# A change to a kernel

A Trainium2 kernel in Tile. Each change is traced through the code before it is run; then its result is given, and at the end why.

## The inputs

From the reference program:

~~~python
D_MODEL = 1024
BATCH = 1
SEQ = 256
DEPTH = 2
PLE_DIM = 256
N_HEADS = 16
HEAD_DIM = 64
ATT_DIM = N_HEADS * HEAD_DIM
NSA_KV_HEADS = 4
NSA_KV_DIM = NSA_KV_HEADS * HEAD_DIM
CMP_BLOCK = 32
CMP_STRIDE = 16
CMP_HIDDEN = 256
SEL_BLOCK = 64
SEL_TOPN = 16
WINDOW = 512
NSA_Q_BLOCK = 64
NSA_PROJ = ATT_DIM + 6 * NSA_KV_DIM + 3 * N_HEADS
MOBA_KV_HEADS = 4
MOBA_KV_DIM = MOBA_KV_HEADS * HEAD_DIM
MOBA_BLOCK = 256
MOBA_TOPK = 3
MOBA_Q_BLOCK = 16
N_GROUPS = 4
EXPERTS_PER_GROUP = 8
N_EXPERTS = N_GROUPS * EXPERTS_PER_GROUP
TOPK_IN_GROUP = 2
D_EXPERT = 128
NORM_EPS = 1e-6
FORCED_SCORE = 1e9
DEPTH_2 = 1
D_MIX = D_MODEL
D_POOL = D_MIX // 2
D_ATTN = D_MIX - D_POOL
POOL_WINDOWS = (2, 4, 8, 16)
N_POOL_GROUPS = len(POOL_WINDOWS)
POOL_GROUP_DIM = D_POOL // N_POOL_GROUPS
N_HEADS_2 = D_ATTN // HEAD_DIM
DILATION_PAIRS = ((128, 1), (512, 4), (2048, 16))
Q_BLOCK = 128
D_PROJ_IN = D_POOL + 3 * D_ATTN
D_FF = 2816
N_MOD = 9
EPS = 1e-6
_drawn_inputs = setup_inputs
def setup_inputs(seed=0):
    out = dict(first_inputs(seed))
    for name, value in second_inputs(seed + 1).items():
        if name != "x":
            out[name + "_2"] = value
    return out
def setup_inputs(seed=0):
    import zlib
    import numpy as np
    out = dict(_drawn_inputs(seed))
    spreads = {}
    factors = {'ln_ple': 2.721,
     'a_ck_pos': 4.009,
     'k_norm_shared': 3.111,
     'b_q_norm': 2.934,
     'moe_b_expert': 3.181,
     'b_ada_2': 4.014,
     'g_ffn1_2': 8.0,
     'g_mix_2': 6.733,
     'pool_scale_2': 8.0,
     'g_ffn2_2': 8.0}
    for name, (base, spread) in spreads.items():
        noise = np.random.default_rng([zlib.crc32(name.encode()), seed]).standard_normal(out[name].shape)
        drawn = base * np.exp(spread * noise) if base else spread * noise
        out[name] = jnp.asarray(drawn.astype(out[name].dtype))
    for name, factor in factors.items():
        out[name] = (out[name] * factor).astype(out[name].dtype)
    return out
~~~

## The kernel

This version passes the check below. Parts that the changes do not touch are left out, as marked.

~~~python
from contextlib import ExitStack
import numpy as np
import concourse.bass as bass
import concourse.tile as tile
from concourse import mybir
F32 = mybir.dt.float32
F32R = mybir.dt.float32r
BF16 = mybir.dt.bfloat16
I32 = mybir.dt.int32
AF = mybir.ActivationFunctionType
OP = mybir.AluOpType
AX = mybir.AxisListType
P = 128
T = 256
D = 1024
KT = 8
# ... lines 17 to 21 left out
class Packed:
    def __init__(self):
        self.at, self.n, self.parts = {}, 0, []
    def add(self, name, a):
        a = np.ascontiguousarray(a, dtype=np.float32).reshape(P, -1)
        self.at[name] = (self.n, a.shape[1])
        self.n += a.shape[1]
        self.parts.append(a)
    def array(self):
        return np.ascontiguousarray(np.concatenate(self.parts, axis=1))
# ... lines 32 to 38 stand in the diff
    n = np.arange(32)[None]
    t = np.arange(T).reshape(2, P)
    d_c = t[:, :, None] - (16 * n[None] + 31)
    d_c = np.where((d_c >= 0) & (n[None] < 15), -d_c, -BIG)
    c.add("dist_c", d_c.transpose(1, 0, 2))
    c.add("valid", (t >= 31).astype(np.float32).T)
# ... lines 45 to 51 stand in the diff
    half = (np.arange(P) // 64)[:, None]
    inv = (np.float64(0.125) / slopes).astype(np.float32)
    c.add("qsc", inv[2 * np.arange(8)[None] + half])
    slopes2 = (2.0 ** (-np.arange(1.0, 9.0))).astype(np.float32)
    inv2 = (0.125 / slopes2).astype(np.float32)
    c.add("qsc2", inv2[2 * np.arange(4)[None] + half])
    mult = ((dist <= 128).astype(np.float32) + (dist % 4 == 0) + (dist % 16 == 0)) * (dist >= 0)
    m.add("dist2", np.where(mult > 0, -dist, -BIG))
    m.add("mult", mult)
    t0 = np.arange(T)
    band = np.zeros((T, 4, T), np.float32)
    for g, w in enumerate((2, 4, 8, 16)):
# ... lines 64 to 66 left out
    m.add("tri", (q < np.arange(P)[None]).astype(np.float32))
    m.add("band", np.concatenate([band[:P].reshape(P, -1), band[P:, :, P:].reshape(P, -1)], axis=1))
    return c, m, slopes, slopes2
def columns(v):
    return np.asarray(v, np.float32).reshape(KT, P).T
def moving_units(w, widths, step=4):
    out, n0 = [], 0
    for width in widths:
        for k0 in range(0, w.shape[0] // P, step):
            b = w[k0 * P:(k0 + step) * P, n0:n0 + width].reshape(-1, P, width)
            out.append(np.ascontiguousarray(b.transpose(1, 0, 2)).ravel())
        n0 += width
    return np.concatenate(out)
def ffn_units(wg, wu, wd):
# ... lines 81 to 87 left out
def lay_out(inp):
    a = {k: np.asarray(v) for k, v in inp.items()}
    c, m, _, _ = shape_constants()
# ... lines 91 to 114 left out
    cols = np.r_[1024:2304, 2560:2608, 2304:2560, 0:1024]
    gu = np.stack([a["moe_w_gate"], a["moe_w_up"]], axis=2).reshape(16, 4, 2, 4, 2, P, P)
# ... lines 117 to 119 left out
    arrays = {
        "x": a["x"][0], "consts": c.array(), "mixc": m.array(), "small": s.array(), "rows": rows, "bias": bias,
        "w_a_in": moving_units(np.ascontiguousarray(w_in[:, cols]), Z_WIDTHS),
        "w_cmp": np.concatenate([moving_units(a[n][0], [256], 8) for n in ("a_ck_w1", "a_cv_w1")]),
# ... lines 124 to 127 left out
        "moe_gu": np.ascontiguousarray(gu), "moe_dn": np.ascontiguousarray(dn),
        "w_gate": np.concatenate([moving_units(a["ple_w_gate"][i], [512, 512]) for i in range(2)]),
        "w_proj": np.concatenate([moving_units(a["ple_w_proj"][i], [D], 2) for i in range(2)]),
# ... lines 131 to 135 left out
        "w_m_out": moving_units(a["w_out_2"][0], [512, 512]),
        "pT": np.ascontiguousarray(a["p"][:, 0].transpose(0, 2, 1)).reshape(2, 2, P, T),
        "b_ada": np.ascontiguousarray(a["b_ada_2"][0]),
    }
    return arrays, c.at, m.at, s.at
class Block:
    def __init__(self, ctx, tc, A, out, c_at, m_at, s_at, dbg=None):
        self.tc, self.nc, self.A, self.out = tc, tc.nc, A, out
        self.c_at, self.m_at, self.s_at, self.dbg = c_at, m_at, s_at, dbg or {}
# ... lines 145 to 151 stand in the diff
        self.wk = pool("work", 2)
        self.st = pool("stat", 2)
        self.pa = pool("pa", 4, space=bass.MemoryType.PSUM)
        self.pb = pool("pb", 4, space=bass.MemoryType.PSUM)
        self.dram = pool("dram", 2, space=bass.MemoryType.DRAM)
        self.flip = 0
    def dump(self, name, ap):
        if name in self.dbg:
            self.nc.gpsimd.dma_start(self.dbg[name], ap)
    def e(self, shape, dtype=F32):
        t = self.ep.tile(shape, dtype, tag="e", name="e")
        return t
    def w4(self, shape, dtype=F32):
        t = self.w4p.tile(shape, dtype, tag="w4", name="w4")
        return t
    def stat(self, shape, tag, dtype=F32, bufs=None):
        t = self.st.tile(shape, dtype, tag=tag, name=tag, bufs=bufs)
        return t
    def psa(self, shape):
        t = self.pa.tile(shape, F32, tag="a", name="a")
        return t
    def psb(self, shape):
        t = self.pb.tile(shape, F32, tag="b", name="b")
        return t
    def c(self, name, lo=0, hi=None):
        o, n = self.c_at[name]
        return self.consts[:, o + lo:o + (n if hi is None else hi)]
    def s(self, name, lo=0, hi=None):
        o, n = self.s_at[name]
        return self.small[:, o + lo:o + (n if hi is None else hi)]
    def copy(self, out, in_, scale=None):
        self.flip ^= 1
        if scale is not None and self.flip:
            self.nc.scalar.activation(out, in_, AF.Identity, scale=scale)
        elif scale is not None:
            self.nc.vector.tensor_scalar(out, in_, scale, None, op0=OP.mult)
        elif self.flip:
            self.nc.scalar.activation(out, in_, AF.Copy)
        else:
            self.nc.vector.tensor_copy(out, in_)
    def unit(self, name, off, n):
        src = self.A[name]
        r = self.raw.tile([P, 2048], F32, tag="raw", name="raw")
        self.nc.sync.dma_start(r[:, :n], bass.AP(tensor=src.tensor, offset=src.offset + off, ap=[[n, P], [1, n]]))
        return r
    def halves(self, raw, n, k):
        nc = self.nc
        m = n // 2
        for i in range(2):
            hi = self.split_p.tile([P, 1024], F32R, tag="hi", name="hi")
            lo = self.split_p.tile([P, 1024], F32R, tag="lo", name="lo")
# ... lines 203 to 206 left out
    def parts(self, hi, lo, src):
        self.nc.scalar.activation(hi, src, AF.Copy)
        self.nc.vector.tensor_tensor(lo, src, hi, op=OP.subtract)
# ... lines 210 to 223 left out
        for _ in range(3):
# ... lines 225 to 227 left out
    def rstd(self):
        nc = self.nc
        ss = self.stat([P, 2, 2], "ss")
        for half in range(2):
            for t in range(2):
                junk = self.w4([P, 512])
                nc.scalar.activation(junk, self.h[:, t, half * 512:(half + 1) * 512], AF.Square,
                                     accum_out=ss[:, t, half:half + 1])
# ... lines 236 to 242 left out
        ps = self.psb([P, 2, T])
# ... lines 244 to 248 left out
    def gained_T(self, gains):
        nc = self.nc
        outs = [(self.e([P, KT, T], F32R), self.e([P, KT, T], F32R)) for _ in gains]
        for k in range(KT // 2):
            ps = self.transposed(self.h, k)
            for g, (hi, lo) in zip(gains, outs):
                for j in range(2):
                    kk = 2 * k + j
# ... lines 257 to 260 left out
    def modulated_T(self, gain, shift, fill):
# ... lines 262 to 264 left out
        hi, lo = self.e([P, KT, T], F32R), self.e([P, KT, T], F32R)
        ps = [self.transposed(self.h, k) for k in range(2)]
# ... lines 267 to 269 left out
        rb = self.wk.tile([P, T], F32, tag="xn", name="rbc", bufs=4)
        nc.vector.tensor_copy(rb, pr)
        for k in range(KT // 2):
            if k >= 2:
                ps.append(self.transposed(self.h, k))
            for j in range(2):
                kk = 2 * k + j
                f = self.wk.tile([P, T], F32, tag="xn", name="xn", bufs=4)
# ... lines 278 to 281 left out
    def dense(self, x, name, widths, put, off=0, K=KT):
        for ci, w in enumerate(widths):
            ps = [self.psa([P, 512]) for _ in range(2)]
            for u in range(K // 4):
                raw = self.unit(name, off, 4 * w)
                off += 4 * P * w
                for k0, hi, lo in self.halves(raw, 4 * w, 4):
                    for kk in range(2):
                        k = 4 * u + k0 + kk
                        for t in range(2):
                            sl = slice(t * P, (t + 1) * P)
# ... lines 293 to 297 left out
    def dense_T(self, x, name, n, put, off):
        ps = [self.psb([P, 2, T]) for _ in range(2)]
        for u in range(2):
            raw = self.unit(name, off, 4 * n * P)
            off += 4 * P * n * P
            for k0, hi, lo in self.halves(raw, 4 * n * P, 4):
                for f in range(n):
                    for kk in range(2):
                        k = 4 * u + k0 + kk
                        sl = slice(f * P, (f + 1) * P)
# ... lines 308 to 312 left out
    def add_h(self, ci, t, ps):
        sl = slice(ci * 512, ci * 512 + 512)
# ... lines 315 to 328 left out
        self.nc.vector.tensor_scalar(qg, sc, gain, None, op0=OP.mult)
# ... lines 330 to 345 left out
    def k_T(self, br, k, gain):
# ... lines 347 to 349 left out
        kd = self.w4([P, 2, 4, 2, 64])
        for t in range(2):
            for hf in range(2):
                nc.vector.tensor_tensor(kd[:, t, :, hf], heads[t], r[:, 4 * t:4 * t + 4, None].to_broadcast([P, 4, 64]),
                                        op=OP.mult)
        kdf = kd.rearrange("p t g h d -> p t (g h d)")
        for i in range(2):
            self.put_k(4 * br + 2 * i, self.transposed(kdf, i), gain)
    def put_k(self, idx, ps, gain):
        nc = self.nc
        for hf, eng in ((0, "s"), (1, "v")):
            sl = slice(64 * hf, 64 * hf + 64)
            dst = self.KB[idx // 4][sl, idx % 4:idx % 4 + 2, hf, :]
            if gain is None:
                self.copy(dst, ps[sl])
            elif eng == "s":
                nc.scalar.activation(dst, ps[sl], AF.Identity, scale=gain[sl])
            else:
                nc.vector.tensor_scalar(dst, ps[sl], gain[sl], None, op0=OP.mult)
    def softmax_T(self, j, kb, QT, slopes, dist, mult, gate):
        nc = self.nc
        s0 = self.psa([P, 2, P])
        nc.tensor.matmul(s0, QT[:, j, 0:P], kb[:, :, 0:P], start=True, stop=True)
        s1 = self.psa([P, 2, T])
        nc.tensor.matmul(s1, QT[:, j, P:T], kb, start=True, stop=True)
# ... lines 375 to 382 stand in the diff
        den = self.stat([P, 4], "den")
        for i, (p, s, a, b) in enumerate(blocks):
            if mult is None:
                nc.scalar.activation(p, p, AF.Exp, bias=m[:, i:i + 1], scale=-1.0, accum_out=den[:, i:i + 1])
            else:
                nc.scalar.activation(p, p, AF.Exp, bias=m[:, i:i + 1], scale=-1.0)
                nc.vector.tensor_tensor_reduce(out=p, in0=p, in1=mult[:, a:b], scale=1.0, scalar=0.0,
                                               op0=OP.mult, op1=OP.add, accum_out=den[:, i:i + 1])
        w = self.stat([P, 4], "w")
        nc.vector.tensor_scalar(den, den, 1e-30, None, op0=OP.max)
        nc.vector.reciprocal(w, den)
        if gate is not None:
            nc.vector.tensor_tensor(w.rearrange("p (t h) -> p t h", t=2), w.rearrange("p (t h) -> p t h", t=2),
                                    gate, op=OP.mult)
        for i, (p, s, a, b) in enumerate(blocks):
            nc.vector.tensor_scalar(p, p, w[:, i:i + 1], None, op0=OP.mult)
        pT = self.pp_p.tile([P, 2, 3 * P], F32, tag="pT", name="pT")
        for hh in range(2):
            ps = self.psb([P, 3 * P])
            nc.tensor.transpose(ps[:, 0:P], p0[:, hh], self.ident)
            nc.tensor.transpose(ps[:, P:2 * P], p1[:, hh, 0:P], self.ident)
            nc.tensor.transpose(ps[:, 2 * P:], p1[:, hh, P:T], self.ident)
            nc.scalar.activation(pT[:, hh], ps, AF.Copy)
        return pT
    def attend(self, oT, pT, v, start, stop):
        mm = self.nc.tensor.matmul
        for hh in range(2):
            mm(oT[64 * hh:64 * hh + 64, :], v(0, hh), pT[:, hh, 0:T], start=start, stop=False)
        for hh in range(2):
            mm(oT[64 * hh:64 * hh + 64, P:T], v(1, hh), pT[:, hh, T:], start=False, stop=stop)
    def compress(self, two):
# ... lines 414 to 417 left out
        for i in range(2):
# ... lines 419 to 434 left out
            for u in range(2):
                raw = self.unit("w_cmp", (2 * i + u) * P * 2048, 2048)
# ... lines 437 to 440 left out
        x2 = self.wk.tile([P, T], F32, tag="xn", name="x2", bufs=4)
# ... lines 442 to 444 left out
        nc.scalar.activation(x2, x2, AF.Tanh, scale=float(np.sqrt(2.0 / np.pi)))
        nc.vector.scalar_tensor_tensor(x2, x2, 1.0, hid, op0=OP.add, op1=OP.mult)
        ps = self.psb([P, 2, P])
# ... lines 448 to 453 left out
        for f in range(2):
            nc.scalar.activation(hk[:, f, :, 0:16], ps[:, f, 0:64].rearrange("p (g n) -> p g n", g=4), AF.Copy,
                                 scale=0.5)
# ... lines 457 to 463 left out
        pv = self.psb([P, 4, 64])
# ... lines 465 to 471 left out
        nc.scalar.activation(junk, pk, AF.Square, accum_out=ss)
# ... lines 473 to 475 left out
        kd = self.wk.tile([P, 2, 64], F32, tag="xn", name="kd", bufs=4)
        for hf in range(2):
            nc.vector.tensor_scalar(kd[:, hf], pk, r, None, op0=OP.mult)
        ps = self.psb([P, 4, 32])
        nc.tensor.transpose(ps.rearrange("p g n -> p (g n)"), kd.rearrange("p h d -> p (h d)"), self.ident)
        for hf in range(2):
            sl = slice(64 * hf, 64 * hf + 64)
            nc.vector.tensor_scalar(self.KC[sl, :, hf], ps[sl], self.s("a_k_norm0")[sl], None, op0=OP.mult)
    def compressed_softmax(self, c, QT, gates, PC):
        nc = self.nc
        pT = self.psb([P, 2, T])
        full = [P, 8, 32]
# ... lines 488 to 492 left out
            p = self.wk.tile(full, F32, tag="xn", name="pc", bufs=4)
# ... lines 494 to 511 left out
    def nsa(self):
# ... lines 513 to 543 left out
        QT = self.e([P, 8, T])
        PC = self.e([P, 4, T])
        aT = None
        def pair(j):
            g = j // 2
            oT = self.psb([P, T])
            for br in range(2):
                pT = self.softmax_T(j, self.KB[br][:, g], QT, self.slopes, self.c("dist"), None,
# ... lines 552 to 571 left out
    def moba(self):
# ... lines 573 to 583 left out
        QT = self.e([P, 8, T])
        off = 0
        for c in range(2):
            q = self.w4([P, 2, 512])
            off = self.dense(xq, "w_b_q", [512], lambda ci, t, ps: self.copy(q[:, t], ps, r[:, t:t + 1]), off)
            self.q_T(QT, c, q, qg)
        aT = (self.e([P, KT, T], F32R), self.e([P, KT, T], F32R))
        for j in range(8):
            g = j // 2
            oT = self.psb([P, T])
            pT = self.softmax_T(j, self.KB[0][:, g], QT, self.slopes, self.c("dist"), None, None)
            self.attend(oT, pT, lambda t, hh: V[:, t, 64 * g:64 * g + 64], True, True)
            self.parts(aT[0][:, j], aT[1][:, j], oT)
            self.fill("moba", j)
            if j == 6:
                self.pp = self.project(1)
        self.dense(aT, "w_b_out", [512, 512], self.add_h)
    def route(self, i, xT, r):
        nc = self.nc
        if i == 0:
            self.tri = self.cp.tile([P, P], BF16, name="tri")
            tri = self.wk.tile([P, P], F32, tag="xn", name="tri_f", bufs=4)
            o, n = self.m_at["tri"]
            nc.gpsimd.dma_start(tri, self.A["mixc"][:, o:o + n])
            nc.vector.tensor_copy(self.tri, tri)
            self.eoff = self.cp.tile([P, 32], BF16, name="eoff")
            nc.vector.tensor_copy(self.eoff, self.c("eoff"))
        bias = self.wk.tile([P, 36], F32, tag="rb", name="rb", bufs=1)
# ... lines 612 to 626 stand in the diff
        gm = self.stat([P, 2], "gm", bufs=1)
        nc.vector.tensor_reduce(gm, lg, axis=AX.X, op=OP.max)
        eq = self.stat([P, 2, 4], "geq", bufs=1)
        nc.vector.tensor_tensor(eq, lg, gm[:, :, None].to_broadcast([P, 2, 4]), op=OP.is_equal)
        nc.vector.tensor_tensor(eq, eq, self.c("rev4")[:, None, :].to_broadcast([P, 2, 4]), op=OP.mult)
        gf = self.stat([P, 2], "gf", bufs=1)
        nc.vector.tensor_reduce(gf, eq, axis=AX.X, op=OP.max)
        nc.vector.tensor_tensor(eq, eq, gf[:, :, None].to_broadcast([P, 2, 4]), op=OP.not_equal)
        le = self.stat([P, 2, 4, 8], "le", bufs=1)
        nc.vector.scalar_tensor_tensor(le, eq[:, :, :, None].to_broadcast([P, 2, 4, 8]), -3e38,
                                       L[:, :, 4:36].rearrange("p t (g e) -> p t g e", g=4), op0=OP.mult, op1=OP.add)
        top = self.stat([P, 2, 8], "top", bufs=1)
        ix = self.stat([P, 2, 8], "ix", mybir.dt.uint32, bufs=1)
        for t in range(2):
            lt = le[:, t].rearrange("p g e -> p (g e)")
            nc.vector.max(top[:, t], lt)
            nc.vector.max_index(ix[:, t], top[:, t], lt)
# ... lines 644 to 646 left out
        nc.vector.tensor_tensor(OH, self.c("iota", 0, 32)[:, None, None, :].to_broadcast([P, 2, 2, 32]),
                                fx[:, :, :, None].to_broadcast([P, 2, 2, 32]), op=OP.is_equal)
        Mb = self.stat([P, 2, 32], "Mb", BF16, bufs=1)
        nc.vector.tensor_tensor(Mb, OH[:, :, 0], OH[:, :, 1], op=OP.add)
        pr = self.psb([P, 2, 32])
        for t in range(2):
            nc.tensor.matmul(pr[:, t], self.ones_b, self.eoff, start=True, stop=False)
            if t:
                nc.tensor.matmul(pr[:, 1], self.ones_b, Mb[:, 0], start=False, stop=False)
# ... lines 656 to 658 left out
        slot = self.stat([P, 2, 2], "slot", bufs=1)
        nc.vector.tensor_reduce(slot, tmp, axis=AX.X, op=OP.add)
        over = self.stat([P, 2, 2], "over", bufs=1)
        nc.vector.scalar_tensor_tensor(over, fx, -float(CAP), slot, op0=OP.mult, op1=OP.add)
        nc.vector.tensor_scalar(over, over, CAP - 0.5, None, op0=OP.is_ge)
        nc.vector.scalar_tensor_tensor(slot, over, 1e6, slot, op0=OP.mult, op1=OP.add)
        return OH, Mb, slot, over, L, gm, top
    def route_rest(self, i, Mb, L, gm, top):
        nc = self.nc
        eg = self.stat([P, 2, 4], "eg", bufs=1)
        nc.vector.tensor_tensor(eg, L[:, :, 0:4], gm[:, :, None].to_broadcast([P, 2, 4]), op=OP.subtract)
        nc.scalar.activation(eg, eg, AF.Exp)
        gw = self.stat([P, 2], "gw", bufs=1)
        nc.vector.tensor_reduce(gw, eg, axis=AX.X, op=OP.add)
        w = self.cp.tile([P, 2, 2], F32, name=f"moe_w{i}")
        ex = self.stat([P, 2], "ex", bufs=1)
        nc.vector.tensor_tensor(ex, top[:, :, 1], top[:, :, 0], op=OP.subtract)
        nc.scalar.activation(ex, ex, AF.Exp)
        den = self.stat([P, 2], "dn", bufs=1)
        nc.vector.scalar_tensor_tensor(den, ex, 1.0, gw, op0=OP.add, op1=OP.mult)
        nc.vector.reciprocal(w[:, :, 0], den)
        nc.vector.tensor_tensor(w[:, :, 1], w[:, :, 0], ex, op=OP.mult)
        pc = self.psb([P, 32])
        for t in range(2):
            nc.tensor.matmul(pc, self.ones_b, Mb[:, t], start=(t == 0), stop=(t == 1))
        full = self.stat([P, 32], "full", bufs=1)
        nc.vector.tensor_scalar(full, pc, CAP + 0.5, None, op0=OP.is_ge)
        n_full = self.stat([P, 1], "nfull", bufs=1)
        nc.vector.tensor_reduce(n_full, full, axis=AX.X, op=OP.add)
        n_full_i = self.stat([P, 1], "nfulli", I32, bufs=1)
# ... lines 689 to 706 stand in the diff
            ps = self.transposed(self.h, k)
# ... lines 708 to 798 stand in the diff
        nc = self.nc
        one = self.stat([P, 32], "one", bufs=1)
        f = self.stat([P, 1], "onef", bufs=1)
        nc.vector.tensor_tensor(one, full, self.c("rev32"), op=OP.mult)
        nc.vector.tensor_reduce(f, one, axis=AX.X, op=OP.max)
        nc.vector.tensor_scalar(one, one, f, None, op0=OP.is_equal)
        nc.vector.tensor_tensor(one, one, full, op=OP.mult)
        nc.vector.tensor_tensor(full, full, one, op=OP.subtract)
        nc.vector.tensor_scalar(f, f, -1.0, 32.0, op0=OP.mult, op1=OP.add)
# ... lines 808 to 810 left out
    def overflow(self, i, xT, r, w, OH, over, full, n_full, first):
        nc = self.nc
        n = nc.values_load(n_full[0:1, 0:1], min_val=0, max_val=32)
        with self.tc.If(n > 0):
            self.whole_expert(i, xT, r, w, OH, over, *first)
        with self.tc.If(n > 1):
            with self.tc.For_i(1, n, 1) as _:
                self.whole_expert(i, xT, r, w, OH, over, *self.next_full(full))
    def whole_expert(self, i, xT, r, w, OH, over, one, ei):
# ... lines 820 to 824 left out
        wg = self.raw.tile([P, KT, 256], F32, tag="raw", name="raw")
        for u in range(4):
            src = self.A["moe_gu"][bass.ds(e4 + 8 * i, 1), u, :, :, bass.ds(e & 3, 1), :]
            nc.sync.dma_start(wg[:, 2 * u:2 * u + 2], src.rearrange("a p k x n -> (a p) k (x n)"))
        wd = self.split_p.tile([P, 2, 512], F32, tag="hi", name="wd")
        for h in range(2):
            src = self.A["moe_dn"][bass.ds(e2 + 16 * i, 1), h, :, bass.ds(e & 1, 1), :]
            nc.sync.dma_start(wd[:, h], src.rearrange("a p x n -> (a p) (x n)"))
        tmp = self.stat([P, 2, 2, 32], "sl", bufs=1)
        nc.vector.tensor_tensor(tmp, OH, one[:, None, None, :].to_broadcast([P, 2, 2, 32]), op=OP.mult)
        mine = self.stat([P, 2, 2], "mine", bufs=1)
        nc.vector.tensor_reduce(mine, tmp, axis=AX.X, op=OP.add)
# ... lines 837 to 839 left out
        nc.vector.tensor_reduce(wt, mine, axis=AX.X, op=OP.add)
        pg = self.psb([P, 2, T])
        for m in range(2):
            for k in range(KT):
                nc.tensor.matmul(pg[:, m], wg[:, k, m * P:(m + 1) * P], xT[:, k], start=(k == 0), stop=(k == KT - 1))
        pr = self.psb([P, T])
        for t in range(2):
            nc.tensor.transpose(pr[:, t * P:(t + 1) * P], r[:, t:t + 1].to_broadcast([P, P]), self.ident)
        rb = self.wk.tile([P, T], F32, tag="xn", name="rbo", bufs=4)
        nc.vector.tensor_copy(rb, pr)
        gu = self.w4([P, 2, T])
        nc.vector.tensor_tensor(gu, pg, rb[:, None, :].to_broadcast([P, 2, T]), op=OP.mult)
        hT = self.wk.tile([P, T], F32, tag="xn", name="hTo", bufs=4)
        nc.scalar.activation(hT, gu[:, 0], AF.Tanh, scale=0.5)
        nc.vector.scalar_tensor_tensor(hT, hT, 1.0, gu[:, 0], op0=OP.add, op1=OP.mult)
        nc.vector.scalar_tensor_tensor(hT, hT, 0.5, gu[:, 1], op0=OP.mult, op1=OP.mult)
        for t in range(2):
            for h in range(2):
                sl = slice(h * 512, (h + 1) * 512)
                py = self.psa([P, 512])
                nc.tensor.matmul(py, hT[:, t * P:(t + 1) * P], wd[:, h], start=True, stop=True)
                nc.vector.scalar_tensor_tensor(self.h[:, t, sl], py, wt[:, t:t + 1], self.h[:, t, sl],
                                               op0=OP.mult, op1=OP.add)
    def project(self, i):
        nc = self.nc
        ph = self.w4([P, 2, T], F32R)
        pl = self.w4([P, 2, T], F32R)
        f = self.w4([P, 2, T])
        nc.gpsimd.dma_start(f, self.A["pT"][i].rearrange("k p t -> p k t"))
        self.parts(ph, pl, f)
        pp = self.e([P, 2, D])
        raw = self.unit("w_proj", i * P * 2048, 2048)
        ws = list(self.halves(raw, 2048, 2))
        for t in range(2):
            sl = slice(t * P, (t + 1) * P)
            for n in range(2):
                ps = self.psa([P, 512])
                for k, hi, lo in ws:
                    self.mm3(ps, (ph[:, k, sl], pl[:, k, sl]),
                             (hi[:, 0, n * 512:(n + 1) * 512], lo[:, 0, n * 512:(n + 1) * 512]), k == 0, k == 1)
                nc.scalar.activation(pp[:, t, n * 512:(n + 1) * 512], ps, AF.Copy, scale=0.5)
        return pp
    def ple(self, i):
# ... lines 883 to 887 left out
        pp = self.pp
        def put(ci, t, ps):
            sl = slice(ci * 512, (ci + 1) * 512)
            g = self.w4([P, 512])
# ... lines 892 to 904 left out
    def ada(self, n):
        nc = self.nc
        v, hf = divmod(n, 2)
        ps = self.psa([P, 512])
        for u in range(2):
            raw = self.unit("w_ada", (2 * n + u) * P * 2048, 2048)
# ... lines 911 to 923 left out
    def add_gated(self, i):
        gt = self.w4([P, D])
        for n in range(2):
# ... lines 927 to 930 left out
            self.nc.scalar.activation(gt[:, n * 512:(n + 1) * 512], ps.rearrange("p k n -> p (k n)"), AF.Copy,
                                      scale=1.0 if i == 1 else 0.5)
        def put(ci, t, ps):
            sl = slice(ci * 512, ci * 512 + 512)
# ... lines 935 to 938 left out
    def ffn(self, i, name):
# ... lines 940 to 944 left out
        def down(n, hT, off, done):
            for u in range(n // 2):
                raw = self.unit(name, off, 2048)
                off += P * 2048
                for k0, hi, lo in self.halves(raw, 2048, 2):
                    f = 2 * u + k0
                    for t in range(2):
                        sl = slice(t * P, (t + 1) * P)
# ... lines 953 to 956 left out
        for n in FF_GROUPS:
            both = self.e([P, 2, 4, T], F32R)
            hT = (both[:, 0], both[:, 1])
            banks = []
            for _ in range(2):
                off = self.dense_T(x, name, n, lambda b, ps: banks.append(ps), off)
            nb = n // 2
            for b in range(nb):
                pg, pu = banks[b], banks[nb + b]
                f = self.w4([P, 2, T])
                nc.scalar.activation(f, pg, AF.Tanh, scale=0.5)
                nc.vector.scalar_tensor_tensor(f, f, 1.0, pg, op0=OP.add, op1=OP.mult)
                nc.vector.scalar_tensor_tensor(f, f, 0.5, pu, op0=OP.mult, op1=OP.mult)
                self.parts(hT[0][:, 2 * b:2 * b + 2], hT[1][:, 2 * b:2 * b + 2], f)
            if pending:
                down(*pending)
            pending = (n, hT, off, done)
            done += n
            off += n * P * D
        down(*pending)
        put = self.add_gated(i)
        for t in range(2):
            for h in range(2):
                put(h, t, acc[t][h])
    def mixer(self):
        nc = self.nc
        x = self.modulated_T(self.mods[:, 4], self.mods[:, 3], ("mixer", 0))
        A = self.A["mixc"]
        o, n = self.m_at["band"]
        band = self.e([P, n])
# ... lines 987 to 994 stand in the diff
        u, v = both[:, 0], both[:, 1]
        QT = self.e([P, 4, T])
        per = D * 512
        self.dense(x, "w_m_in", [512], lambda ci, t, ps: self.copy(u[:, t], ps), off=0)
        def put_q(b, ps):
            for j in range(2):
                nc.scalar.activation(QT[:, 2 * b + j], ps[:, j], AF.Identity, scale=self.c("qsc2", 2 * b + j, 2 * b + j + 1))
        self.dense_T(x, "w_m_in", 4, put_q, per)
        self.dense_T(x, "w_m_in", 4, lambda b, ps: self.put_k(2 * b, ps, None), 2 * per)
        self.dense(x, "w_m_in", [512], lambda ci, t, ps: self.copy(v[:, t], ps), off=3 * per)
        aT = (self.e([P, KT, T], F32R), self.e([P, KT, T], F32R))
        for g in range(4):
            sl = slice(g * P, (g + 1) * P)
            ps = self.psb([P, T])
            nc.tensor.matmul(ps, u[:, 0, sl], b0[:, g], start=True, stop=False)
            nc.tensor.matmul(ps[:, P:], u[:, 1, sl], b1[:, g], start=False, stop=True)
            pl = self.wk.tile([P, T], F32, tag="xn", name="pool", bufs=4)
            self.copy(pl, ps)
            ps = self.psb([P, T])
            nc.tensor.matmul(ps, wp[:, sl], pl, start=True, stop=True)
            nc.scalar.activation(aT[0][:, g], ps, AF.Identity, scale=self.s("pool_scale", g, g + 1))
            nc.vector.scalar_tensor_tensor(aT[1][:, g], ps, self.s("pool_scale", g, g + 1), aT[0][:, g],
# ... lines 1017 to 1023 stand in the diff
    def finish(self):
        nc = self.nc
        r = self.rstd()
        g = self.w4([P, D])
        rows = self.A["rows"]
        nc.gpsimd.dma_start(g, bass.AP(tensor=rows.tensor, offset=rows.offset, ap=[[0, P], [1, D]]))
        o = self.e([P, 2, D])
        for t in range(2):
            nc.vector.scalar_tensor_tensor(o[:, t], self.h[:, t], r[:, t:t + 1], g, op0=OP.mult, op1=OP.mult)
            nc.sync.dma_start(self.out[t * P:(t + 1) * P], o[:, t])
    FILL = {("nsa", j): n for j, n in enumerate(([0], [1], [2], [3], [4], [5], [], []))}
    FILL.update({("moba", j): n for j, n in enumerate(([8], [9], [10], [11], [14], [15], [], []))})
# ... lines 1036 to 1039 left out
    def run(self):
        nc = self.nc
        n_c, n_s = self.A["consts"].shape[1], self.A["small"].shape[1]
        self.h = self.cp.tile([P, 2, D], F32, name="h")
        self.consts = self.cp.tile([P, n_c], F32, name="consts")
        self.small = self.cp.tile([P, n_s], F32, name="small")
        nc.sync.dma_start(self.small, self.A["small"])
        nc.sync.dma_start(self.consts[:, 0:P], self.A["consts"][:, 0:P])
        for t in range(2):
            nc.sync.dma_start(self.h[:, t], self.A["x"][t * P:(t + 1) * P])
        nc.gpsimd.dma_start(self.consts[:, P:], self.A["consts"][:, P:])
        self.ident = self.c("ident")
        self.ones_b = self.cp.tile([P, P], BF16, name="ones_b")
        nc.vector.memset(self.ones_b, 1.0)
        _, _, self.slopes, self.slopes2 = shape_constants()
        self.KB = []
# ... lines 1056 to 1081 left out
def build(tc, A, out, c_at, m_at, s_at, dbg=None):
    with ExitStack() as ctx:
        Block(ctx, tc, A, out, c_at, m_at, s_at, dbg).run()
def kernel(**inputs):
# ... lines 1086 to 1089 left out
    A = {k: nc.dram_tensor("in_" + k, v.shape, mybir.dt.from_np(v.dtype), kind="ExternalInput").ap()
# ... lines 1091 to 1096 left out
~~~

## The check

Each version is built for the chip and then run in the instruction-level simulator with its race detector on. The run must end, and the outputs must be finite and agree with the reference within bounds. A version can fail by a data race, a semaphore race, a deadlock, NaN or inf, wrong values, a read of memory that it has not written, or a refusal by the build. The simulator fills memory that was never written with NaN and refuses most reads of bytes that still belong to an earlier tile. Tile gives a tile its slot at its first write; tiles of one tag take their slots in the order in which the code first writes them, while other ready work may be reordered; a deadlock over slots is found when the kernel is built.

## Change 1, to the kernel above

~~~diff
--- before.py
+++ after.py
@@ -32,7 +32,7 @@
 def shape_constants():
     c, m = Packed(), Packed()
     q = np.arange(P)[:, None]
-    dist = np.concatenate([q - np.arange(P)[None], P + q - np.arange(T)[None]], axis=1)
+    dist = P + q - np.arange(T)[None]
     c.add("ident", np.eye(P))
     c.add("ones", np.ones((P, 1)))
     c.add("dist", np.where(dist >= 0, -dist, -BIG))
@@ -45,7 +45,6 @@
     c.add("iota", np.tile(np.arange(256)[None], (P, 1)))
     c.add("rev4", np.tile(np.arange(4, 0, -1)[None], (P, 1)))
     c.add("eoff", np.tile(CAP / P * np.arange(32)[None], (P, 1)))
-    c.add("sid", np.arange(P)[:, None] + 128.0 * np.arange(8)[None])
     c.add("rev32", np.tile(np.arange(32, 0, -1)[None], (P, 1)))
     slopes = (2.0 ** (-8.0 * np.arange(1, 17) / 16)).astype(np.float32)
     c.add("slope", np.tile(slopes[None], (P, 1)))
@@ -145,7 +144,7 @@
         pool = lambda name, bufs, **kw: ctx.enter_context(tc.tile_pool(name=name, bufs=bufs, **kw))
         self.cp = pool("const", 1)
         self.ep = pool("e", 6)
-        self.raw = pool("raw", 5)
+        self.raw = pool("raw", 6)
         self.split_p = pool("split", 4)
         self.w4p = pool("w4", 5)
         self.pp_p = pool("p", 2)
@@ -375,8 +374,8 @@
         m = self.stat([P, 4], "m")
         p = self.pp_p.tile([P, 6 * P], F32, tag="p", name="p")
         p0, p1 = p[:, 0:2 * P].rearrange("p (h k) -> p h k", h=2), p[:, 2 * P:].rearrange("p (h k) -> p h k", h=2)
-        blocks = [(p0[:, 0], s0[:, 0], 0, P), (p0[:, 1], s0[:, 1], 0, P),
-                  (p1[:, 0], s1[:, 0], P, 3 * P), (p1[:, 1], s1[:, 1], P, 3 * P)]
+        blocks = [(p0[:, 0], s0[:, 0], P, 2 * P), (p0[:, 1], s0[:, 1], P, 2 * P),
+                  (p1[:, 0], s1[:, 0], 0, 2 * P), (p1[:, 1], s1[:, 1], 0, 2 * P)]
         for i, (p, s, a, b) in enumerate(blocks):
             nc.vector.tensor_tensor_reduce(out=p, in0=s, in1=dist[:, a:b], scale=-float(slopes[2 * j + i % 2]),
                                            scalar=3e38, op0=OP.add, op1=OP.min, accum_out=m[:, i:i + 1])
@@ -612,15 +611,12 @@
         b = self.A["bias"]
         nc.gpsimd.dma_start(bias, bass.AP(tensor=b.tensor, offset=b.offset + 36 * i, ap=[[0, P], [1, 36]]))
         wr = self.s(f"router{i}").rearrange("p (k n) -> p k n", n=36)
-        pl = self.psb([P, T])
-        for k in range(KT):
-            nc.tensor.matmul(pl[0:36], wr[:, k], xT[:, k], start=(k == 0), stop=(k == KT - 1))
-        lT = self.wk.tile([36, T], F32, tag="xn", name="lT", bufs=4)
-        nc.vector.tensor_copy(lT, pl[0:36])
         pt = self.psb([P, 2, 36])
         L = self.stat([P, 2, 36], "L", bufs=1)
-        for t in range(2):
-            nc.tensor.transpose(pt[:, t], lT[:, t * P:(t + 1) * P], self.ident[0:36, 0:36])
+        for k in range(KT):
+            for t in range(2):
+                nc.tensor.matmul(pt[:, t], xT[:, k, t * P:(t + 1) * P], wr[:, k], start=(k == 0 and t == 0),
+                                 stop=(k == KT - 1), skip_group_check=True)
         for t in range(2):
             nc.vector.scalar_tensor_tensor(L[:, t], pt[:, t], r[:, t:t + 1], bias, op0=OP.mult, op1=OP.add)
         lg = L[:, :, 0:4]
@@ -689,18 +685,10 @@
         nc.vector.tensor_copy(n_full_i, n_full)
         first = self.next_full(full)
         return w, full, n_full_i, first
-    def on_all(self, src, tag):
-        ps = self.psb([P, 2, T])
-        for c in range(2):
-            for t in range(2):
-                self.nc.tensor.transpose(ps[:, c, t * P:(t + 1) * P], src[:, t, c:c + 1].to_broadcast([P, P]),
-                                         self.ident)
-        r = self.wk.tile([P, 2, T], F32, tag=tag, name=tag, bufs=1)
-        self.copy(r, ps)
-        return r
     def moe(self, i):
         nc = self.nc
         gain = self.s(f"ln_ffn{i}")
+        xh = (self.e([P, 2, D], F32R), self.e([P, 2, D], F32R))
         r = self.rstd()
         xT = self.e([P, KT, T])
         for k in range(4):
@@ -708,91 +696,125 @@
             for j in range(2):
                 kk = 2 * k + j
                 self.copy(xT[:, kk], ps[:, j], gain[:, kk:kk + 1])
+        for t in range(2):
+            self.parts(xh[0][:, t], xh[1][:, t], self.h[:, t])
         OH, Mb, slot, over, L, gm, top = self.route(i, xT, r)
-        xh = (self.e([P, 2, D], F32R), self.e([P, 2, D], F32R))
-        for t in range(2):
-            nc.scalar.activation(xh[0][:, t], self.h[:, t], AF.Identity, scale=r[:, t:t + 1])
-            nc.vector.scalar_tensor_tensor(xh[1][:, t], self.h[:, t], r[:, t:t + 1], xh[0][:, t],
-                                           op0=OP.mult, op1=OP.subtract)
+        rw = self.stat([P, 2, 2, 2], "rw", bufs=1)
         slg = self.stat([P, 4, 2, 2], "slg", bufs=1)
         for gq in range(1, 4):
             nc.vector.tensor_scalar(slg[:, gq], slot, -256.0 * gq, None, op0=OP.add)
-        w = None
-        for gq in range(4):
-            G = self.wk.tile([P, 2, 256], F32R, tag="G", name="G", bufs=1)
+        st = {}
+        def slots(gq):
+            G = self.pp_p.tile([P, 2, 256], F32R, tag="pT", name="G")
+            G1 = [self.pp_p.tile([P, 2, 256], F32, tag="p", name="G1") for _ in range(2)]
             for t in range(2):
-                g1 = self.wk.tile([P, 256], F32, tag="xn", name="g1", bufs=4)
                 at = slg[:, gq, t] if gq else slot[:, t]
-                nc.vector.tensor_scalar(g1, self.c("iota"), at[:, 0:1], None, op0=OP.is_equal)
-                nc.vector.scalar_tensor_tensor(G[:, t], self.c("iota"), at[:, 1:2], g1,
+                nc.vector.tensor_scalar(G1[t][:, 0], self.c("iota"), at[:, 0:1], None, op0=OP.is_equal)
+                nc.vector.scalar_tensor_tensor(G[:, t], self.c("iota"), at[:, 1:2], G1[t][:, 0],
                                                op0=OP.is_equal, op1=OP.add)
-            xg = self.e([P, KT, 256])
-            for k in range(4):
-                ps = self.psb([P, 2, 256])
-                for j in range(2):
-                    sl = slice((2 * k + j) * P, (2 * k + j + 1) * P)
-                    for n, (t, part) in enumerate(((0, 0), (0, 1), (1, 0), (1, 1))):
-                        nc.tensor.matmul(ps[:, j], xh[part][:, t, sl], G[:, t], start=(n == 0), stop=(n == 3))
-                    self.copy(xg[:, 2 * k + j], ps[:, j], gain[:, 2 * k + j:2 * k + j + 1])
-            if w is None:
-                w, full, n_full, first = self.route_rest(i, Mb, L, gm, top)
-                sb = self.on_all(slot, "sb")
-                cwb = self.on_all(w, "cwb")
-            back = []
-            for pp in range(2):
-                quad = 2 * gq + pp
-                GT = self.wk.tile([P, T], F32R, tag="GT", name="GT")
-                sid = self.c("sid", quad, quad + 1)
-                cws = self.stat([P, 2], "cws")
+                nc.gpsimd.tensor_tensor(G1[t][:, 1], G[:, t], G1[t][:, 0], op=OP.subtract)
+            st[gq] = (G, G1, self.e([P, KT, 256]), [])
+        def gather(gq, k):
+            G, _, xg, _ = st[gq]
+            ps = self.psb([P, 2, 256])
+            for j in range(2):
+                sl = slice((2 * k + j) * P, (2 * k + j + 1) * P)
+                for n, (t, part) in enumerate(((0, 0), (0, 1), (1, 0), (1, 1))):
+                    nc.tensor.matmul(ps[:, j], xh[part][:, t, sl], G[:, t], start=(n == 0), stop=(n == 3))
+                self.copy(xg[:, 2 * k + j], ps[:, j], gain[:, 2 * k + j:2 * k + j + 1])
+        def gate_up(gq, pp, u):
+            _, _, xg, pgs = st[gq]
+            if u == 0:
+                pgs.append(self.psa([P, 2, P]))
+            q8 = 8 * i + 2 * gq + pp
+            wg = self.unit("moe_gu", (4 * q8 + u) * P * 2048, 2048).rearrange("p (k x n) -> p k x n", k=2, x=4)
+            for kk in range(2):
+                k = 2 * u + kk
+                for x in range(4):
+                    o = pp * P + 32 * x
+                    nc.tensor.matmul(pgs[pp][32 * x:32 * x + 32], xg[:, k, o:o + 32], wg[:, kk, x],
+                                     start=(k == 0), stop=(k == KT - 1))
+        def weights_down(q8):
+            wd = []
+            for n in range(2):
+                for y in range(2):
+                    d = self.split_p.tile([P, 2, 512], F32, tag=("hi", "lo")[y], name="wd")
+                    nc.sync.dma_start(d, self.A["moe_dn"][2 * q8 + y, n])
+                    wd.append(d)
+            return wd
+        def finish(gq, pp, wd):
+            G, G1, _, pgs = st[gq]
+            cols = slice(pp * P, (pp + 1) * P)
+            pv = self.psb([P, 2, 256])
+            for t in range(2):
                 for c in range(2):
-                    g1 = self.wk.tile([P, 256], F32, tag="xn", name="g1", bufs=4)
-                    nc.vector.scalar_tensor_tensor(g1, sb[:, c], sid, cwb[:, c], op0=OP.is_equal, op1=OP.mult,
-                                                   accum_out=cws[:, c:c + 1])
-                g1 = self.wk.tile([P, 256], F32, tag="xn", name="g1", bufs=4)
-                nc.vector.tensor_scalar(g1, sb[:, 0], sid, None, op0=OP.is_equal)
-                nc.vector.scalar_tensor_tensor(GT, sb[:, 1], sid, g1, op0=OP.is_equal, op1=OP.add)
-                cw = self.stat([P, 1], "cw")
-                nc.vector.tensor_tensor(cw, cws[:, 0:1], cws[:, 1:2], op=OP.add)
-                q8 = 8 * i + quad
-                pg = self.psb([P, 2, P])
-                for u in range(4):
-                    wg = self.unit("moe_gu", (4 * q8 + u) * P * 2048, 2048).rearrange("p (k x n) -> p k x n", k=2, x=4)
-                    for kk in range(2):
-                        k = 2 * u + kk
-                        for x in range(4):
-                            o = pp * P + 32 * x
-                            nc.tensor.matmul(pg[32 * x:32 * x + 32], xg[:, k, o:o + 32], wg[:, kk, x],
-                                             start=(k == 0), stop=(k == KT - 1))
-                hb = self.wk.tile([P, P], F32, tag="hb", name="hb")
-                nc.scalar.activation(hb, pg[:, 0], AF.Tanh, scale=0.5)
-                nc.vector.scalar_tensor_tensor(hb, hb, 1.0, pg[:, 0], op0=OP.add, op1=OP.mult)
-                nc.vector.scalar_tensor_tensor(hb, hb, 0.5, pg[:, 1], op0=OP.mult, op1=OP.mult)
-                pt = self.psb([P, P])
-                nc.tensor.transpose(pt, hb, self.ident)
-                hT = self.wk.tile([P, P], F32, tag="hT", name="hT")
-                nc.scalar.activation(hT, pt, AF.Copy)
-                yh, yl = self.w4([P, D], F32R), self.w4([P, D], F32R)
-                for n in range(2):
-                    py = self.psa([P, 512])
-                    wd = []
-                    for y in range(2):
-                        d = self.split_p.tile([P, 2, 512], F32, tag=("hi", "lo")[y], name="wd")
-                        nc.sync.dma_start(d, self.A["moe_dn"][2 * q8 + y, n])
-                        wd.append(d)
-                    for x in range(4):
-                        nc.tensor.matmul(py[32 * x:32 * x + 32], hT[:, 32 * x:32 * x + 32], wd[x // 2][:, x % 2],
-                                         start=True, stop=True)
-                    sl = slice(n * 512, (n + 1) * 512)
-                    nc.scalar.activation(yh[:, sl], py, AF.Identity, scale=cw)
-                    nc.vector.scalar_tensor_tensor(yl[:, sl], py, cw, yh[:, sl], op0=OP.mult, op1=OP.subtract)
-                back += [(GT, yh), (GT, yl)]
+                    nc.tensor.matmul(pv[:, 0, 0:2], G1[t][:, c, cols], rw[:, t, c], start=(t + c == 0),
+                                     stop=(t + c == 2))
+            for t in range(2):
+                nc.tensor.transpose(pv[:, 1, t * P:(t + 1) * P], G[:, t, cols].bitcast(F32), self.ident)
+            GT = self.wk.tile([P, T], F32R, tag="GT", name="GT")
+            nc.scalar.activation(GT, pv[:, 1], AF.Copy)
+            sv = self.stat([P, 4], "sv")
+            nc.vector.tensor_copy(sv[:, 0:2], pv[:, 0, 0:2])
+            nc.vector.tensor_scalar(sv[:, 2:3], sv[:, 0:1], 0.5, None, op0=OP.mult)
+            nc.vector.tensor_tensor(sv[:, 3:4], sv[:, 0:1], sv[:, 2:3], op=OP.mult)
+            cw = sv[:, 1:2]
+            pg = pgs[pp]
+            hb = self.wk.tile([P, P], F32, tag="hb", name="hb")
+            nc.scalar.activation(hb, pg[:, 0], AF.Tanh, scale=sv[:, 2:3])
+            nc.vector.scalar_tensor_tensor(hb, hb, 1.0, pg[:, 0], op0=OP.add, op1=OP.mult)
+            nc.vector.scalar_tensor_tensor(hb, hb, sv[:, 3:4], pg[:, 1], op0=OP.mult, op1=OP.mult)
+            pt = self.psb([P, P])
+            nc.tensor.transpose(pt, hb, self.ident)
+            hT = self.wk.tile([P, P], F32, tag="hT", name="hT")
+            nc.scalar.activation(hT, pt, AF.Copy)
+            yh, yl = self.w4([P, D], F32R), self.w4([P, D], F32R)
+            for n in range(2):
+                py = self.psa([P, 512])
+                for x in range(4):
+                    nc.tensor.matmul(py[32 * x:32 * x + 32], hT[:, 32 * x:32 * x + 32], wd[2 * n + x // 2][:, x % 2],
+                                     start=True, stop=True)
+                sl = slice(n * 512, (n + 1) * 512)
+                nc.scalar.activation(yh[:, sl], py, AF.Identity, scale=cw)
+                nc.vector.scalar_tensor_tensor(yl[:, sl], py, cw, yh[:, sl], op0=OP.mult, op1=OP.subtract)
+            return [(GT, yh), (GT, yl)]
+        def combine(back):
             for n in range(2):
                 for t in range(2):
                     ps = self.psa([P, 512])
                     for b, (GT, y) in enumerate(back):
                         nc.tensor.matmul(ps, GT[:, t * P:(t + 1) * P], y[:, n * 512:(n + 1) * 512],
-                                         start=(b == 0), stop=(b == 3))
+                                         start=(b == 0), stop=(b == len(back) - 1))
                     self.add_h(n, t, ps)
+        slots(0)
+        for k in range(4):
+            gather(0, k)
+            if k:
+                gate_up(0, 0, k - 1)
+        gate_up(0, 0, 3)
+        w, full, n_full, first = self.route_rest(i, Mb, L, gm, top)
+        nc.vector.tensor_copy(rw[:, :, :, 0], r[:, :, None].to_broadcast([P, 2, 2]))
+        nc.vector.tensor_copy(rw[:, :, :, 1], w)
+        for gq in range(4):
+            q8 = 8 * i + 2 * gq
+            wd0 = weights_down(q8)
+            if gq == 3:
+                wd1 = weights_down(q8 + 1)
+            for u in range(4):
+                gate_up(gq, 1, u)
+            if gq < 3:
+                wd1 = weights_down(q8 + 1)
+                slots(gq + 1)
+                for k in range(4):
+                    gather(gq + 1, k)
+            back = finish(gq, 0, wd0)
+            if gq == 3:
+                combine(back)
+                back = []
+            else:
+                for u in range(4):
+                    gate_up(gq + 1, 0, u)
+            combine(back + finish(gq, 1, wd1))
             if gq == 2:
                 self.overflow(i, xT, r, w, OH, over, full, n_full, first)
     def next_full(self, full):
@@ -987,8 +1009,8 @@
         nc.gpsimd.dma_start(band, A[:, o:o + n])
         b0 = band[:, 0:1024].rearrange("p (g t) -> p g t", g=4)
         b1 = band[:, 1024:].rearrange("p (g t) -> p g t", g=4)
-        dm = self.e([P, 768])
-        nc.gpsimd.dma_start(dm, A[:, 0:768])
+        dm = self.w4([P, 2 * T])
+        nc.gpsimd.dma_start(dm, A[:, 0:2 * T])
         wp = self.w4([P, 512])
         nc.gpsimd.dma_start(wp, self.A["w_pool"])
         both = self.e([P, 2, 2, 512])
@@ -1017,7 +1039,7 @@
                                            op0=OP.mult, op1=OP.subtract)
         for j in range(4):
             oT = self.psb([P, T])
-            pT = self.softmax_T(j, self.KB[0][:, j], QT, self.slopes2, dm[:, 0:384], dm[:, 384:768], None)
+            pT = self.softmax_T(j, self.KB[0][:, j], QT, self.slopes2, dm[:, 0:T], dm[:, T:], None)
             self.attend(oT, pT, lambda t, hh: v[:, t, j * P + 64 * hh:j * P + 64 * hh + 64], True, True)
             self.parts(aT[0][:, 4 + j], aT[1][:, 4 + j], oT)
         self.dense(aT, "w_m_out", [512, 512], self.add_gated(1))
~~~

### Trace

1. The diff in order.
   - `dist` shrinks from 384 to 256 columns, which also narrows `dist2` and `mult`.
   - `sid` is removed.
   - Pool `raw` goes from 5 to 6 buffers.
   - `blocks` in `softmax_T` gets new column ranges.
   - The router computes `pt` directly, with tokens on partitions.
   - `on_all` is removed, with tags `sb` and `cwb`.
   - `moe` fills `xh` through `parts` from raw `self.h`, and adds stat tile `rw`.
   - `slots` puts `G` in `pp_p` tag `pT` and two `G1` tiles in `pp_p` tag `p`.
   - `gather` uses `psb`, and `gate_up` uses `psa` and `raw`.
   - `weights_down` uses `split_p` tags `hi` and `lo`.
   - `finish` uses `pv` and `pt` in `psb`, `py` in `psa`, and `yh`, `yl` in `w4`. `combine` uses `psa`.
   - A new driver loop runs over `gq`.
   - In the mixer, `dm` moves from `e` to `w4` with 512 columns.

2. Do the distances still match? `dist = P + q - np.arange(T)`. For the first query tile, columns 128 to 255 give P + q - (128 + k) = q - k, which is the old first block. For the second tile, columns 0 to 255 give 128 + q - k, the old second block. `blocks` uses `P, 2 * P` and `0, 2 * P` accordingly. In the mixer, `dist2` and `mult` are the first two entries added to `m` in the printed lines, 256 columns each, so `A[:, 0:2 * T]` holds both, and `dm[:, 0:T]` with `dm[:, T:]` splits them correctly.

3. Does `dm` in `w4` exhaust its 5 slots? It takes 2 KiB, and project's `w4([P, 2, T])` has the same size. `dm` and `wp` are held through the mixer, and the printed mixer lines ask for no other `w4` before `add_gated`. Two of 5 are held, so this closes.

4. Router group: is `start=(k == 0 and t == 0)` enough for both halves? `pt` is 2*36*4 = 288 bytes, one bank. The Trainium skill's page on PSUM says a start matmul clears the bits of the whole bank over the written quadrants. At k=0, t=0 the bits clear and columns 0-35 are set. At k=0, t=1 columns 36-71 have clear bits and are overwritten. At k=4 both halves add, and at k=7 both end. Output `[P, 36]` is `xT` (128 columns) transposed times `wr[:, k]`. The values are right.

5. Scaling: `xh` now holds h without r. `pv[:, 0, 0:2]` sums `G1[t][:, c]` transposed times `rw[:, t, c]`, giving r and w for each slot. Only t=c=0 starts, all four matmuls hit the same two columns, and t=c=1 stops. `sv` holds r, w, 0.5r and 0.5r*r. Tanh takes 0.5*r*g. The product (1+tanh)*g*0.5r*r*u equals silu(r*g)*(r*u). The old result is reproduced. An empty slot gives r = w = 0, which stays finite. The later transposes go to `pv[:, 1]` in the same bank; the sum is already complete, and clearing bits leaves data alone.

6. Legality of `nc.gpsimd.tensor_tensor(G1[t][:, 1], G[:, t], G1[t][:, 0], ...)`: all operands are SBUF. `G1[:, 1]` becomes the indicator of choice 1, and `G1[:, 0]` that of choice 0. Each is written before its readers in `finish`. `rw` is fully written from `r` and `w` before the first `finish`.

7. Tag `e` (6 slots): `xh` takes 2, `xT` 1, `xg` 1, and `self.pp` may take 1. The last read of `xg(gq)` is `gate_up(gq, 1, 3)`, written before the first `gather(gq+1, 0)`, so even two `xg` tiles at once would fit. Tags `hi` and `lo`: `wd0` takes 2 of each and `wd1` 2 of each, exactly 4. Their writers are independent DMAs, and their readers in `finish` precede the next group's loads. These close unless `finish` itself cannot be reached.

8. Tag `p` in `pp_p`: the pool is `self.pp_p = pool("p", 2)`, and `G1 = [... tag="p" ... for _ in range(2)]` passes no `bufs`. The tag therefore has 2 slots. `slots(0)` writes `G1(0)[0]` into one and `G1(0)[1]` into the other. Who reads them last? `finish(0, 0)` and `finish(0, 1)`, through `nc.tensor.matmul(pv[:, 0, 0:2], G1[t][:, c, cols], ...)`. Columns 0-127 are read by the first call, 128-255 by the second.

9. In the driver at gq = 0 the order is `weights_down(q8)`, `gate_up(0, 1, u)`, `weights_down(q8 + 1)`, `slots(1)`, `gather(1, 0..3)`, then `finish(0, 0, wd0)`. `slots(1)` needs slots for `G1(1)[0]` and `G1(1)[1]`, but both are still held by group 0. Can reordering hoist `finish(0, 0)` and `finish(0, 1)` above `slots(1)`, since their data does not depend on it?

10. Their first instruction writes `pv = self.psb(...)`, tag `b`, 4 slots. Tiles of tag `b` are first written in code order. Ahead of this `pv` stand the four `ps` tiles of `gather(1, 0)` to `gather(1, 3)`. The first write of `gather(1, 0)`'s `ps` is `matmul(ps[:, j], xh[part][:, t, sl], G[:, t], ...)` with G of group 1. That `G(1)[:, 0]` is written by `scalar_tensor_tensor(G[:, t], self.c("iota"), at[:, 1:2], G1[t][:, 0], ...)`, which reads `G1(1)[0][:, 0]`.

11. The chain, link by link: the first write of `G1(1)[0]` waits for the release of `G1(0)[0]`. That waits for the `pv` matmuls of both `finish(0, 0)` and `finish(0, 1)`. The first `pv` waits in tag `b` order behind `ps` of `gather(1, 0)`. That matmul waits for `G(1)`, and `G(1)` waits for `G1(1)[0]`. The chain closes on itself. Free `b` banks do not help, because the link is first-write order rather than bank count.

12. Does tag `pT` save it? `G(0)` and `G(1)` fit its 2 slots, yet `G(1)` still cannot be computed without `G1(1)`. Earlier users of tag `p` are attention tiles whose readers all precede; they only leave both slots free for group 0. The loop meets this on its first trip, gq = 0 of the first `moe` call; nothing in it depends on runtime values.

13. Weighing: distances, router bits, scale algebra, `w4`, `e` and `split` hold on the printed lines. The one fault is the two-slot tag `p`, asked for four simultaneous `G1` tiles across the software pipeline, with the releasing reads queued behind gathers that need the new tiles. It is independent of timing and would be met while slots are assigned, before any value could be compared. The forecast is a slot deadlock found at build.

Verdict before the run: it deadlocks (chance of passing: 6 in 100).

### Result

The version deadlocked.

~~~text
DeadlockException: Deadlock detected!
Tile wd_2511 (needed by I-2512, InstDMACopy from kernel.py::742) is waiting for a slot of tag 'hi' of pool 'split' (bufs=4); all of that tag's slots are held by wd_2261, wd_2265, wd_2310, wd_2314.
Tile wd_2513 (needed by I-2514, InstDMACopy from kernel.py::742) is waiting for a slot of tag 'lo' of pool 'split' (bufs=4); all of that tag's slots are held by wd_2263, wd_2267, wd_2312, wd_2316.
Tile G1_2319 (needed by I-2321, InstTensorScalarPtr from kernel.py::712) is waiting for a slot of tag 'p' of pool 'p' (bufs=2); all of that tag's slots are held by G1_2133, G1_2134.
Tile raw_2540 (needed by I-2541, InstDMACopy from kernel.py::194) is waiting for a slot of tag 'raw' (without tag= or offset=, a tile's tag is its name) of pool 'raw' (bufs=6); all of that tag's slots are held by raw_2410, raw_2420, raw_2430, raw_2440, raw_2520, raw_2530.
If the tiles on a line above must be live at the same time, raise bufs= for their tag or give some of them another tag.
  line 1115, in kernel: with tile.TileContext(nc) as tc:
~~~

## Trying a fix

Steps 8 to 11 found it: G1_2319, first written by I-2321, belongs to group 1, while G1_2133 and G1_2134 of group 0 hold tag 'p' (bufs=2). The waits on 'hi', 'lo' and 'raw' are loads queued behind that cycle. Group 0's reads of G1 must precede `slots(1)`.

~~~diff
--- before.py
+++ after.py
@@ -743,6 +743,6 @@
                     wd.append(d)
             return wd
-        def finish(gq, pp, wd):
-            G, G1, _, pgs = st[gq]
+        def prepare(gq, pp):
+            G, G1, _, _ = st[gq]
             cols = slice(pp * P, (pp + 1) * P)
             pv = self.psb([P, 2, 256])
@@ -759,6 +759,9 @@
             nc.vector.tensor_scalar(sv[:, 2:3], sv[:, 0:1], 0.5, None, op0=OP.mult)
             nc.vector.tensor_tensor(sv[:, 3:4], sv[:, 0:1], sv[:, 2:3], op=OP.mult)
+            return GT, sv
+        def finish(gq, pp, wd, made):
+            GT, sv = made
             cw = sv[:, 1:2]
-            pg = pgs[pp]
+            pg = st[gq][3][pp]
             hb = self.wk.tile([P, P], F32, tag="hb", name="hb")
             nc.scalar.activation(hb, pg[:, 0], AF.Tanh, scale=sv[:, 2:3])
@@ -798,4 +801,5 @@
         for gq in range(4):
             q8 = 8 * i + 2 * gq
+            made = [prepare(gq, pp) for pp in range(2)]
             wd0 = weights_down(q8)
             if gq == 3:
@@ -808,5 +812,5 @@
                 for k in range(4):
                     gather(gq + 1, k)
-            back = finish(gq, 0, wd0)
+            back = finish(gq, 0, wd0, made[0])
             if gq == 3:
                 combine(back)
@@ -815,5 +819,5 @@
                 for u in range(4):
                     gate_up(gq + 1, 0, u)
-            combine(back + finish(gq, 1, wd1))
+            combine(back + finish(gq, 1, wd1, made[1]))
             if gq == 2:
                 self.overflow(i, xT, r, w, OH, over, full, n_full, first)
~~~

Every read of `G1` now precedes the next `slots`, so two slots suffice and no SBUF is added. Both `GT` and both `sv` tiles live until `combine` or `finish`, filling their two slots each; the next pair follows that `combine`. Each `pv` frees its bank before the gathers need it. `psa` peaks at four, `w4` at four plus whatever `add_h` takes. A numeric or build fault hidden by the deadlock remains the main risk. Chance of passing: 83 in 100.

The patched version deadlocked.

~~~text
DeadlockException: Deadlock detected!
Tile a_3080 (needed by I-3025, BassTileConditionalBlock from kernel.py::840) is waiting for a slot of tag 'a' (without tag= or offset=, a tile's tag is its name) of pool 'pa' (bufs=4); only 1 of that tag's slots is held (by a_2922), but this control-flow block can't start until as many are free as its body uses.
If the tiles on a line above must be live at the same time, raise bufs= for their tag or give some of them another tag.
  line 1119, in kernel: with tile.TileContext(nc) as tc:
~~~

### A second try, on top of the first

The first fault is gone: 'p' no longer appears, and a second deadlock that it hid shows. I-3025, a conditional block, waits on tag 'a' of pool 'pa' (bufs=4), with one slot held by a_2922. Its body calls `whole_expert`, whose two nested loops make four `py` tiles, so all four slots must be free. At `gq == 2` the driver runs `gate_up(3, 0, u)` before `overflow`; its `pgs` tile, which a_2922 must be, is read only by `finish(3, 0, ...)` in the next trip, behind the block. The change's software pipeline carried that tile across the block. As the body stands, no such tile may be live there, and four banks cannot become five: `pa` and `pb` already take all eight. Running these four `gate_up` calls right after `overflow` leaves the other trips pipelined.

~~~diff
--- before.py
+++ after.py
@@ -816,5 +816,5 @@
                 combine(back)
                 back = []
-            else:
+            elif gq < 2:
                 for u in range(4):
                     gate_up(gq + 1, 0, u)
@@ -822,4 +822,6 @@
             if gq == 2:
                 self.overflow(i, xT, r, w, OH, over, full, n_full, first)
+                for u in range(4):
+                    gate_up(gq + 1, 0, u)
     def next_full(self, full):
         nc = self.nc
~~~

At the block every `psa` tile of groups 0 to 2 has been read, so all four slots can free. Only `xh`, `xT`, `xg(3)`, `G(3)` and `G1(3)` among the large tiles stay live, and the body takes no slot of tags `e`, `p` or `pT`. Group 3 then holds two `pgs` and two `py` tiles, four in all. The arithmetic is unchanged; a later build fault or a numeric fault stays possible. Chance of passing: 85 in 100.

The patched version passed the check.

The patched version passed, so both deadlocks are gone; it was not run on a chip. The patch cures them. It gives up the overlap of group 3's first-half `gate_up` with group 2's second `finish` and its `combine`; calling `overflow` after the loop is another place, which was not run. The first forecast's "`psa` peaks at four" missed the block: one `pgs` plus four `py` is five. In the second, the list that begins "Only `xh`" wrongly counts `xh`, whose last reads, in `gather(3, 3)`, stand before the block; it also leaves out `self.pp`, likely live, and "the body takes no slot" rests partly on left-out lines.

## Why change 1 failed

Tiles of one tag are first written in code order, the rule stated with the check, so reads that release a slot must not stand behind writes that need it. Before the change each `g1` that was read at all was read right after it was written, in a tag of four slots.

By the second message, a conditional block starts only when as many slots are free as its body uses. The kernel before the change had no `pa` tile open across `overflow`: its gate and up product came from `psb`, within its own group.

On a chip. The build stops while the instructions are being ordered, so no program exists and nothing reaches a chip.

The trace in hindsight. The forecast of a slot deadlock at build was right. Steps 8 to 11 decided the case and hold. Step 13's "The one fault" did not: the first patch uncovered a second deadlock, in `pa`, a pool that step 1 listed but no step counted across `overflow`. Step 7 counted `hi` and `lo` at exactly 4 and made its closure depend on `finish` being reached, which is how those lines appear. The trace did not follow `raw`, whose wait is a consequence. Step 12's "first `moe` call" is likely; the message does not name the call. Step 7's possible `self.pp` slot and step 3's mixer count rest partly on left-out lines. The patches leave the router, the distances and the scale algebra of steps 2, 4 and 5 as they were, and the pass supports those closures in the simulator.

To carry over. When a loop is pipelined so that the next group's tiles are first written before the current group is finished, list the last reader of each current tile and check that the tag holds both groups, or that those reads can be done before the new first writes. Check also whether the releasing instruction writes a tile of a tag whose earlier tiles need the new slots. For a conditional block inside the loop, add the tiles left open across it to those its body uses.
